# A change to a kernel

A Trainium2 kernel in Tile. Each change is traced through the code before it is run; then its result is given, and at the end why.

## The inputs

From the reference program:

~~~python
D_MODEL = 1024
BATCH = 1
SEQ = 256
DEPTH = 1
HEAD_DIM = 64
SWA_HEADS = 4
SWA_KV_HEADS = 2
SWA_WINDOW = 128
SWA_BLOCK = 128
MOBA_HEADS = 4
MOBA_BLOCK = 256
MOBA_TOPK = 3
MOBA_QCHUNK = 64
DN_HEADS = 4
DN_HEAD_DIM = 128
DN_CONV = 4
DN_CHUNK = 64
D_FF = 2816
FFN_CONV = 3
NORM_EPS = 1e-6
NEG_INF = -1e30
SWA_Q = SWA_HEADS * HEAD_DIM
SWA_KV = SWA_KV_HEADS * HEAD_DIM
MOBA_W = MOBA_HEADS * HEAD_DIM
DN_W = DN_HEADS * DN_HEAD_DIM
MIX_WIDTH = SWA_Q + MOBA_W + DN_W
IN_SPLIT_SIZES = (SWA_Q, SWA_KV, SWA_KV, MOBA_W, MOBA_W, MOBA_W, 3 * DN_W, DN_W, DN_HEADS, DN_HEADS)
IN_WIDTH = SWA_Q + 2 * SWA_KV + 3 * MOBA_W + 4 * DN_W + 2 * DN_HEADS
kernel_name = 'hybrid_swa_moba_gdn_block'
_drawn_inputs = setup_inputs
def setup_inputs(seed: int = 0) -> dict:
    key = jax.random.key(seed)
    ks = jax.random.split(key, 16)
    f32 = jnp.float32
    def nrm(k, shape, scale):
        return jax.random.normal(k, shape, f32) * scale
    dt = jnp.exp(jax.random.uniform(ks[6], (DEPTH, DN_HEADS), f32)
                 * (math.log(0.1) - math.log(0.001)) + math.log(0.001))
    return {
        'x': nrm(ks[0], (BATCH, SEQ, D_MODEL), 1.0),
        'mix_pre_norm': 1.0 + nrm(ks[1], (DEPTH, D_MODEL), 0.05),
        'w_in': nrm(ks[2], (DEPTH, D_MODEL, IN_WIDTH), D_MODEL ** -0.5),
        'swa_sinks': nrm(ks[3], (DEPTH, SWA_HEADS), 0.5),
        'dn_conv_w': nrm(ks[4], (DEPTH, DN_CONV, 3 * DN_W), DN_CONV ** -0.5),
        'dn_a_log': jnp.log(jax.random.uniform(ks[5], (DEPTH, DN_HEADS), f32, 1.0, 16.0)),
        'dn_dt_bias': dt + jnp.log(-jnp.expm1(-dt)),
        'dn_norm': 1.0 + nrm(ks[7], (DEPTH, DN_HEAD_DIM), 0.05),
        'w_out': nrm(ks[8], (DEPTH, MIX_WIDTH, D_MODEL), MIX_WIDTH ** -0.5),
        'mix_post_norm': 1.0 + nrm(ks[9], (DEPTH, D_MODEL), 0.05),
        'ffn_pre_norm': 1.0 + nrm(ks[10], (DEPTH, D_MODEL), 0.05),
        'w_up': nrm(ks[11], (DEPTH, D_MODEL, 2 * D_FF), D_MODEL ** -0.5),
        'ffn_conv_w': nrm(ks[12], (DEPTH, FFN_CONV, 2 * D_FF), FFN_CONV ** -0.5),
        'ffn_conv_b': nrm(ks[13], (DEPTH, 2 * D_FF), 0.02),
        'w_down': nrm(ks[14], (DEPTH, D_FF, D_MODEL), D_FF ** -0.5),
        'ffn_post_norm': 1.0 + nrm(ks[15], (DEPTH, D_MODEL), 0.05),
    }
def setup_inputs(seed=0):
    import zlib
    import numpy as np
    out = dict(_drawn_inputs(seed))
    spreads = {}
    factors = {'ffn_conv_b': 3.456}
    for name, (base, spread) in spreads.items():
        noise = np.random.default_rng([zlib.crc32(name.encode()), seed]).standard_normal(out[name].shape)
        drawn = base * np.exp(spread * noise) if base else spread * noise
        out[name] = __import__('jax').numpy.asarray(drawn.astype(out[name].dtype))
    for name, factor in factors.items():
        out[name] = (out[name] * factor).astype(out[name].dtype)
    return out
~~~

## The kernel

This version passes the check below. Parts that the changes do not touch are left out, as marked.

~~~python
from contextlib import ExitStack
import concourse.bass as bass
import concourse.tile as tile
from concourse import mybir
from concourse._compat import with_exitstack
F32 = mybir.dt.float32
F32R = mybir.dt.float32r
I32 = mybir.dt.int32
AF = mybir.ActivationFunctionType
ALU = mybir.AluOpType
AX = mybir.AxisListType
P = 128
S = 256
NT = S // P
D = 1024
KT = D // P
H = 4
FF = 2816
NP = FF // P
EPS = 1e-6
BIG = 1e30
N_GDN = 12
N_ATT = 7
W_BVA = 392
PRM = 48 + 44 * 4 + 1
C_ID, C_U, C_MC, C_LV = 0, 128, 256, 384
C_AB = C_LV + 6 * 32
C_SL = C_AB + 512
C_W = C_SL + 4
HL = 6
CH_M = 1024
NEWT = 0
PLAN = """
g0 x g1 g2 G g3 n d0 a0 a1 d1 k g4 i a2 g5 p0 g6 g7 I2 A1 v1 I3 g8 g9 I4 g10 I5 j A0 g11 v0 J r0 r1 q z0 c z1 X C o0 o1 a3 a4 a5 t1 a6 t0 p1 v2 t2 t3 v3
"""
CH_F = 256
FL = 6
TM = 3
BORD = "00 01 02 10 11 12 20 21 22 30 31 32"
WARM = 12
CH_B = W_BVA
WO = "40 41 50 51 60 00 10 20 30 70 u u 610 710 010 110 210 310 | 611 711 011 111 | 211 311"
LATE = 5
SP = [0, 0, 4, 4]
@with_exitstack
def hybrid_block(ctx: ExitStack, tc, a):
    nc = tc.nc
    V, A, G, T = nc.vector, nc.scalar, nc.gpsimd, nc.tensor
    cp = ctx.enter_context(tc.tile_pool(name="cp", bufs=1))
    wp = ctx.enter_context(tc.tile_pool(name="wp", bufs=3))
    ps = ctx.enter_context(tc.tile_pool(name="ps", bufs=4, space=bass.MemoryType.PSUM))
    def mm(name):
        return ps.tile([P, 512], F32, tag="mm", name=name)
    def sm(name):
        return ps.tile([P, 512], F32, tag="sm", name=name)
    def v4(t):
        return t.rearrange("p (h c) -> p h c", h=H)
    def hs(t, h):
        return t[:, h * P:(h + 1) * P]
    def newton(pool, w, n, name):
        r = pool.tile([P, n], F32, tag=f"nr{n}", name=f"{name}_r")
        V.tensor_scalar(r.bitcast(I32), w.bitcast(I32), -0.5, 1597463007.0 - 2.0 ** 22 - 2.0 ** 31, ALU.mult, ALU.add)
        t = pool.tile([P, n], F32, tag=f"nt{n}", name=f"{name}_t")
        for _ in range(3):
            if NEWT == 0:
                V.tensor_tensor(t, r, r, ALU.mult)
                V.tensor_tensor(t, t, w, ALU.mult)
                V.scalar_tensor_tensor(r, t, 1.5, r, ALU.subtract, ALU.mult)
            elif NEWT == 1:
                G.tensor_tensor(t, r, r, ALU.mult)
                G.tensor_tensor(t, t, w, ALU.mult)
                V.scalar_tensor_tensor(r, t, 1.5, r, ALU.subtract, ALU.mult)
            else:
                G.tensor_tensor(t, r, r, ALU.mult)
                G.tensor_tensor(t, t, w, ALU.mult)
                G.tensor_scalar(t, t, 1.5, None, ALU.subtract)
                G.tensor_tensor(r, t, r, ALU.mult)
        return r
    def rms_scale(pool, parts, name, meanwhile=None):
        w0 = pool.tile([P, 1], F32, tag="nw0", name=f"{name}_w0")
        V.tensor_scalar(w0, parts[0], -0.5 / D, -0.5 * EPS, ALU.mult, ALU.add)
        w = pool.tile([P, 1], F32, tag="nw", name=f"{name}_w")
        V.scalar_tensor_tensor(w, parts[1], -0.5 / D, w0, ALU.mult, ALU.add)
        s = pool.tile([P, 1], F32, tag="ns", name=f"{name}_s")
        A.activation(s, w, AF.Sqrt, scale=-2.0)
        if meanwhile:
            meanwhile()
        r = pool.tile([P, 1], F32, tag="nr", name=f"{name}_r")
        V.reciprocal(r, s)
        t = pool.tile([P, 1], F32, tag="nt", name=f"{name}_t")
        V.tensor_scalar(t, r, r, w, ALU.mult, ALU.mult)
        V.scalar_tensor_tensor(r, t, 1.5, r, ALU.add, ALU.mult)
        return r
    def warm(pool, func, src, name):
        t = pool.tile([P, 1], F32, name=name)
        A.activation(t, src, func, scale=0.0)
    def two(pool, tag, name):
        return [pool.tile([P, 1], F32, tag=f"{tag}{j}", name=f"{name}{j}") for j in range(2)]
    def load(src, name):
        w = src.shape[1] * (src.shape[2] if len(src.shape) == 3 else 1)
        raw = wp.tile([P, 2048], F32, tag="raw", name=f"{name}_raw")
        nc.sync.dma_start(raw[:, :w], src)
        return raw
    def split(raw, c, step, name, chunk=1024, pool=None, tag="", bufs=None):
        pool, bufs = pool or wp, bufs or HL
        hi = pool.tile([P, 1024], F32R, tag=f"{tag}hi", bufs=bufs, name=f"{name}_hi{c}")
        lo = pool.tile([P, 1024], F32R, tag=f"{tag}lo", bufs=bufs, name=f"{name}_lo{c}")
        for b in range(0, step, chunk):
            e = min(b + chunk, step)
            A.copy(hi[:, b:e], raw[:, c + b:c + e])
            V.tensor_tensor(lo[:, b:e], raw[:, c + b:c + e], hi[:, b:e].bitcast(F32), ALU.subtract)
        return hi, lo
    def load_split(src, w, name, *rest, raw=None):
        raw = load(src, name) if raw is None else raw
        step = w // 2 if w > 1024 else w
        return [split(raw, c, step, name, *rest) for c in range(0, w, step)]
    def split_evac(hi, lo, src, scale=None):
        if scale is None:
            return A.copy(hi, src), V.tensor_tensor(lo, src, hi.bitcast(F32), ALU.subtract)
        return (A.activation(hi, src, AF.Copy, scale=scale),
                V.scalar_tensor_tensor(lo, src, scale, hi.bitcast(F32), ALU.mult, ALU.subtract))
    cst = cp.tile([P, C_W], F32, name="cst")
    prm = cp.tile([P, PRM], F32, name="prm")
    row = cp.tile([P, 12], F32, name="row")
    xt = [cp.tile([P, D], F32, name=f"xt{n}") for n in range(NT)]
    zero = cp.tile([P, 1], F32, name="zero")
    G.memset(zero, 0.0)
    bias = cst[:, C_AB:C_AB + 512].rearrange("p (g c) -> p g c", g=2)
    qsc = cst[:, C_SL:C_SL + 4]
    ident = cst[:, C_ID:C_ID + P]
    umat = cst[:, C_U:C_U + P]
    cw = prm[:, 0:48].rearrange("p (c w) -> p c w", w=4)
    fw = prm[:, 48:48 + 176].rearrange("p (c w) -> p c w", w=4)
    dnn = prm[:, PRM - 1:PRM]
    sinks, alog, dtb = row[:, 0:4], row[:, 4:8], row[:, 8:12]
    hT_hi = cp.tile([P, KT, S], F32R, name="hT_hi")
    hT_lo = cp.tile([P, KT, S], F32R, name="hT_lo")
    mT_hi = cp.tile([P, KT, S], F32R, name="mT_hi")
    mT_lo = cp.tile([P, KT, S], F32R, name="mT_lo")
    def norm_transpose(src, r, w, xn, n, name):
        pts = []
        for j in range(2):
            c = slice(j * 512, (j + 1) * 512)
            V.scalar_tensor_tensor(xn[:, c], src[:, c], r, w[j], ALU.mult, ALU.mult)
            pts.append(sm(f"{name}_p{n}{j}"))
            for q in range(4):
                T.transpose(hs(pts[j], q), xn[:, (4 * j + q) * P:(4 * j + q + 1) * P], ident)
        return pts
    def h_evac(pts, n, j):
        ks, ts = slice(4 * j, 4 * j + 4), slice(n * P, (n + 1) * P)
        pt = v4(pts[j])
        A.copy(hT_hi[:, ks, ts], pt)
        V.tensor_tensor(hT_lo[:, ks, ts], pt, hT_hi[:, ks, ts].bitcast(F32), ALU.subtract)
    def passes(hi, lo, hhi, hlo):
        return ((hi, hhi), (hi, hlo), (lo, hhi))
    def proj_cm(pt, w):
        hi, lo = w
        i = 0
        for k in range(KT):
            for x, h in passes(hi, lo, hT_hi, hT_lo):
                T.matmul(pt[:, :S], x[:, k * P:(k + 1) * P], h[:, k, :], start=(i == 0), stop=(i == 3 * KT - 1))
                i += 1
    def proj_tm(pt, ws, n, wd):
        i = 0
        for k in range(KT):
            (hi, lo), c = ws[k // 2], k % 2 * wd
            for x, h in passes(hi, lo, hT_hi, hT_lo):
                T.matmul(pt[:, :wd], h[:, k, n * P:(n + 1) * P], x[:, c:c + wd],
                         start=(i == 0), stop=(i == 3 * KT - 1))
                i += 1
    with ExitStack() as mctx:
        mp = mctx.enter_context(tc.tile_pool(name="mp", bufs=1))
        kp = mctx.enter_context(tc.tile_pool(name="kp", bufs=2))
        pre = mp.tile([P, KT], F32, name="pre")
        nc.scalar.dma_start(pre, a["pre"])
        ones = mp.tile([P, P], F32, name="ones")
        G.memset(ones, 1.0)
        fx = [mp.tile([P, 2 * (S + W_BVA)], F32, tag=t, name=f"fx{k}") for k, t in enumerate(("R", "gb", "DL", "L"))]
        for k in range(KT // 2):
            nc.sync.dma_start(fx[k], a["fx"][:, k, :])
        early = {"wg0": load(a["wg"][:, 0:2].rearrange("p t c -> p (t c)"), "wg0")}
        nc.sync.dma_start(cst[:, 0:P], a["cst"][:, 0:P])
        nc.sync.dma_start(prm, a["prm"])
        nc.sync.dma_start(row, a["row"].to_broadcast([P, 12]))
        nc.sync.dma_start(cst[:, P:], a["cst"][:, P:])
        def weights(src, c, total, per, store, name):
            if c == len(store):
                k = min(per, total - c)
                store.extend(load_split(src[:, c:c + k].rearrange("p t c -> p (t c)"), k * src.shape[2], name, CH_M,
                                        raw=early.pop(name, None)))
        R = mp.tile([P, NT, H, P], F32, tag="R", name="R")
        kT = mp.tile([P, H, S], F32, name="kT")
        qT = mp.tile([P, H, S], F32, name="qT")
        vT = mp.tile([P, H, S], F32, tag="vz", name="vT")
        Ef = mp.tile([P, 8, P], F32, name="Ef")
        gb = mp.tile([P, NT, H, P], F32, tag="gb", name="gb")
        DL = mp.tile([P, NT, H, P], F32, tag="DL", name="DL")
        L = mp.tile([P, NT * H, P], F32, tag="L", name="L")
        kd = mp.tile([P, H, P], F32, name="kd")
        kb = mp.tile([P, H, P], F32, name="kb")
        va = mp.tile([P, NT, 384], F32, name="va")
        ba = mp.tile([P, NT, 8], F32, name="ba")
        wz, wg, wa = [], [], []
        rx = mp.tile([P, NT], F32, name="rx")
        rh = mp.tile([P, NT], F32, name="rh")
        rbc = mp.tile([P, S], F32, name="rbc")
        pt = [mm(f"pb{n}") for n in range(NT)]
        with tc.manual_schedule(engines={V.engine, A.engine, T.engine}):
            warm(cp, AF.Sqrt, zero, "warm_s")
            idle = mm("idle")
            for i in range(WARM):
                T.matmul(hs(idle, i % 4), ones, ones, start=True, stop=True)
            w, sq = [], []
            for j in range(KT // 2):
                xs = fx[j][:, 0:2 * S]
                sq.append(kp.tile([P, 2 * S], F32, tag="jk", name=f"n1_sq{j}"))
                G.tensor_tensor(sq[j], xs, xs, ALU.mult)
                if 0 < j < KT // 2 - 1:
                    G.tensor_tensor(sq[j], sq[j - 1], sq[j], ALU.add)
                for k in (2 * j, 2 * j + 1):
                    x = xs[:, k % 2 * S:(k % 2 + 1) * S]
                    A.activation(hT_hi[:, k, :], x, AF.Copy, scale=pre[:, k:k + 1])
                    V.scalar_tensor_tensor(hT_lo[:, k, :], x, pre[:, k:k + 1], hT_hi[:, k, :].bitcast(F32),
                                           ALU.mult, ALU.subtract)
                w.append(split(fx[j], 2 * S, 2 * W_BVA, f"wb{j}", CH_B))
            V.tensor_tensor(sq[-1], sq[-2], sq[-1], ALU.add)
            order = BORD.split()
            for s in order:
                k, i = 2 * int(s[0]), int(s[1])
                x, h = passes(*w[k // 2], hT_hi, hT_lo)[i]
                for b in range(2):
                    for n in range(NT):
                        T.matmul(pt[n][:, :W_BVA], h[:, k + b, n * P:(n + 1) * P], x[:, b * W_BVA:(b + 1) * W_BVA],
                                 start=(s == order[0] and b == 0), stop=(s == order[-1] and b == 1))
            ss = sm("p_ss")
            for j in range(2):
                T.matmul(ss[:, :S], ones, sq[-1][:, j * S:(j + 1) * S], start=(j == 0), stop=(j == 1))
            rw = kp.tile([P, S], F32, tag="cv", name="rw")
            V.tensor_scalar(rw, ss[:, :S], -0.5 / D, -0.5 * EPS, ALU.mult, ALU.add)
            rs = kp.tile([P, S], F32, tag="th", name="rs")
            A.activation(rs, rw, AF.Sqrt, scale=-2.0)
            V.reciprocal(rbc, rs)
            V.tensor_tensor(rs, rbc, rbc, ALU.mult)
            V.tensor_tensor(rs, rs, rw, ALU.mult)
            V.scalar_tensor_tensor(rbc, rs, 1.5, rbc, ALU.add, ALU.mult)
        def token_rows():
            pr = sm("p_r")
            for n in range(NT):
                T.transpose(hs(pr, n), rbc[:, n * P:(n + 1) * P], ident)
            V.tensor_copy(rx, pr[:, :NT * P].rearrange("p (n c) -> p n c", n=NT)[:, :, 0])
            G.tensor_scalar(rh, rx, 0.5, None, ALU.mult)
            for n in range(NT):
                V.tensor_scalar(ba[:, n, :], pt[n][:, 384:392], rx[:, n:n + 1], None, ALU.mult)
                A.activation(va[:, n, :], pt[n][:, :384], AF.Copy, scale=rx[:, n:n + 1])
        def x_rows():
            for n in range(NT):
                nc.sync.dma_start(xt[n], a["x"][n * P:(n + 1) * P, :])
        def gdn(c):
            weights(a["wg"], c, N_GDN, 2, wg, f"wg{c}")
            pt = mm(f"pg{c}")
            proj_cm(pt, wg[c])
            m = kp.tile([P, S], F32, tag="cm", name=f"cm{c}")
            V.tensor_tensor(m, pt[:, :S], rbc, ALU.mult)
            t = kp.tile([P, S], F32, tag="cv", name=f"cv{c}")
            A.activation(t, m, AF.Copy, scale=cw[:, c, 3:4])
            for s in range(1, 4):
                V.scalar_tensor_tensor(t[:, s:], m[:, :S - s], cw[:, c, 3 - s:4 - s], t[:, s:],
                                       ALU.mult, ALU.add)
            th = kp.tile([P, S], F32, tag="th", name=f"th{c}")
            A.activation(th, t, AF.Tanh, scale=0.5)
            V.scalar_tensor_tensor((kT, qT, vT)[c // 4][:, c % 4, :], th, 1.0, t, ALU.add, ALU.mult)
        aT = mp.tile([P, N_ATT, S], F32, name="aT")
        def att(c):
            weights(a["wa"], c, N_ATT, 2, wa, f"wa{c}")
            pt = mm(f"pa{c}")
            proj_cm(pt, wa[c])
            if c in (0, 1, 3, 4):
                i = c if c < 2 else c - 1
                V.scalar_tensor_tensor(aT[:, c, :], pt[:, :S], qsc[:, i:i + 1], rbc, ALU.mult, ALU.mult)
            else:
                V.tensor_tensor(aT[:, c, :], pt[:, :S], rbc, ALU.mult)
        ident_r = mp.tile([P, P], F32R, name="ident_r")
        mask_r = mp.tile([P, P], F32R, name="mask_r")
        dn5 = mp.tile([P, 1], F32, name="dn5")
        nsk = mp.tile([P, H], F32, name="nsk")
        def gt(name, pool=kp):
            return pool.tile([P, NT, H], F32, name=name)
        beta, g = gt("g_beta", mp), gt("g_g", mp)
        gc = mp.tile([P, 2, NT, H], F32, name="gc")
        kd_e = mp.tile([P, H], F32, name="kd_e")
        eg1 = mp.tile([P, H], F32, name="eg1")
        def gates():
            G.tensor_copy(ident_r, ident)
            G.tensor_copy(mask_r, cst[:, C_MC:C_MC + P])
            y, th, ab, ex = gt("g_y"), gt("g_th"), gt("g_ab"), gt("g_ex")
            G.tensor_tensor(y, ba[:, :, 4:8], dtb.unsqueeze(1).to_broadcast([P, NT, H]), ALU.add)
            A.activation(th, ba[:, :, 0:4], AF.Tanh, scale=0.5)
            G.tensor_scalar(beta, th, 0.5, 0.5, ALU.mult, ALU.add)
            V.scalar_tensor_tensor(ab, y, -1.0, y, ALU.mult, ALU.min)
            A.activation(ex, ab, AF.Exp)
            ea = kp.tile([P, H], F32, name="g_ea")
            A.activation(ea, alog, AF.Exp)
            s1, s2, po = gt("g_s1"), gt("g_s2"), gt("g_po")
            G.tensor_scalar(s1, ex, 2.0, None, ALU.add)
            V.reciprocal(s1, s1)
            G.tensor_tensor(s1, ex, s1, ALU.mult)
            G.tensor_tensor(s2, s1, s1, ALU.mult)
            G.tensor_scalar(po, s2, 1.0 / 15, None, ALU.mult)
            for d in (13, 11, 9, 7, 5, 3):
                V.scalar_tensor_tensor(po, po, 1.0 / d, s2, ALU.add, ALU.mult)
            V.scalar_tensor_tensor(po, po, 1.0, s1, ALU.add, ALU.mult)
            G.tensor_scalar(y, y, 0.0, None, ALU.max)
            V.scalar_tensor_tensor(po, po, 2.0, y, ALU.mult, ALU.add)
            V.scalar_tensor_tensor(g, po, -1.0, ea.unsqueeze(1).to_broadcast([P, NT, H]), ALU.mult, ALU.mult)
            V.tensor_copy(gb, g.unsqueeze(3).to_broadcast([P, NT, H, P]))
            pc = sm("p_gc")
            g8 = g.rearrange("p n h -> p (n h)")
            T.matmul(pc[:, 0:8], umat, g8, start=True, stop=True)
            T.matmul(pc[:, 8:16], ones, g8, start=True, stop=True)
            V.tensor_copy(gc.rearrange("p a n h -> p (a n h)"), pc[:, :16])
            kd_in = kp.tile([P, H], F32, name="kd_in")
            G.tensor_tensor(kd_in, gc[:, 1, 0], gc[:, 0, 0], ALU.subtract)
            A.activation(kd_e, kd_in, AF.Exp)
            A.activation(eg1, gc[:, 0, 1], AF.Exp)
        def decays(n):
            pg = sm(f"p_gr{n}")
            T.matmul(pg, ident_r, mask_r.unsqueeze(1).to_broadcast([P, H, P]), start=True, stop=False)
            for h in range(H):
                T.matmul(hs(pg, h), gb[:, n, h, :], umat, start=False, stop=(h == H - 1))
            for h in range(H):
                A.activation(DL[:, n, h, :], hs(pg, h), AF.Exp, bias=gc[:, 0, n, h:h + 1], scale=-1.0)
        ssk = mp.tile([P, NT * H], F32, name="ssk")
        bk = mp.tile([P, 8], F32, name="bk")
        bp = mp.tile([P, 8], F32, name="bp")
        hb = mp.tile([P, 8], F32, name="hb")
        kbs = mp.tile([P, H], F32, name="kbs")
        def keys():
            pks = []
            for n in range(NT):
                pk = sm(f"p_kt{n}")
                pks.append(pk)
                for h in range(H):
                    T.transpose(hs(pk, h), kT[:, h, n * P:(n + 1) * P], ident)
                for h in range(H):
                    j = kp.tile([P, P], F32, tag="junk", name=f"jk{n}{h}")
                    A.activation(j, hs(pk, h), AF.Square, accum_out=ssk[:, n * H + h:n * H + h + 1])
            rw = kp.tile([P, 8], F32, name="rk_w")
            G.tensor_scalar(rw, ssk, 0.5, 2 * EPS, ALU.mult, ALU.add)
            rk = newton(kp, rw, 8, "rk")
            G.tensor_tensor(bk, beta.rearrange("p n h -> p (n h)"), rk, ALU.mult)
            G.tensor_tensor(bp, bk, rk, ALU.mult)
            for n in range(NT):
                pG = sm(f"p_G{n}")
                for h in range(H):
                    kk = kT[:, h, n * P:(n + 1) * P]
                    T.matmul(hs(pG, h), kk, kk, start=True, stop=True)
                for h in range(H):
                    s = n * H + h
                    V.scalar_tensor_tensor(L[:, s, :], hs(pG, h), bp[:, s:s + 1], DL[:, n, h, :],
                                           ALU.mult, ALU.mult)
            G.tensor_scalar(hb, bk, 0.5, None, ALU.mult)
            V.scalar_tensor_tensor(kbs, bp[:, 4:8], -1.0, eg1, ALU.mult, ALU.mult)
            for h in range(H):
                A.activation(kd[:, h, :], hs(pks[0], h), AF.Copy, scale=kd_e[:, h:h + 1])
                A.activation(kb[:, h, :], hs(pks[1], h), AF.Copy, scale=kbs[:, h:h + 1])
        lv = cst[:, C_LV:C_LV + 6 * 32].rearrange("p (m c) -> p m c", m=6)
        Q = [slice(32 * q, 32 * q + 32) for q in range(4)]
        inv = dict(Ef=Ef)
        def lvb(i):
            return lv[:, i:i + 1, :].to_broadcast([P, 8, 32])
        def blk(tag, name, bufs=2):
            return kp.tile([P, 8, 32], F32, tag=tag, bufs=bufs, name=name)
        def c8(t):
            return t[:, :256].rearrange("p (s c) -> p s c", s=8)
        def inv1():
            Ef = inv["Ef"]
            G.memset(Ef, 0.0)
            D64 = inv["D64"] = mp.tile([64, 8, 64], F32, tag="qd", name="D64")
# ... lines 379 to 385 left out
            M = blk("Mb", "M1")
            V.tensor_tensor(M, Lc, lvb(1), ALU.mult)
            Dc = inv["D"] = blk("Dc", "Dc1")
            V.tensor_tensor(Dc, lvb(0), M, ALU.subtract)
            Ec = inv["E"] = blk("Ec", "Ec1", 1)
            V.transpose(Ec, Dc)
        def inv2(i):
            Dc, Ec = inv["D"], inv["E"]
            M = blk("Mb", f"M{i}")
            V.tensor_tensor(M, inv["Lc"], lvb(i), ALU.mult)
            pY = sm(f"p_Y{i}")
            for s in range(8):
                for sl in Q:
                    T.matmul(pY[sl, s * 32:s * 32 + 32], M[sl, s, :], Ec[sl, s, :], start=True, stop=True)
            Y = blk("Yc", f"Y{i}", 1)
            A.copy(Y, c8(pY))
            pD = sm(f"p_D{i}")
            for s in range(8):
                for sl in Q:
                    T.matmul(pD[sl, s * 32:s * 32 + 32], Y[sl, s, :], Dc[sl, s, :], start=True, stop=True)
            Dn = inv["D"] = blk("Dc", f"Dc{i}")
            V.tensor_tensor(Dn, Dc, c8(pD), ALU.subtract)
            En = inv["E"] = blk("Ec", f"Ec{i}", 1)
            V.transpose(En, Dn)
        def inv32():
            Dc, Ec, Ef, D64 = inv["D"], inv["E"], inv["Ef"], inv["D64"]
            pY = sm("p_Y32")
            for t in range(2):
                up, dn = Q[2 * t], Q[2 * t + 1]
                for s in range(8):
                    T.matmul(pY[up, s * 32:s * 32 + 32], L[dn, s, up], Ec[dn, s, :], start=True, stop=True)
            Y = blk("Yc", "Y32", 1)
            V.tensor_copy(Y[Q[0]], c8(pY)[Q[0]])
# ... lines 419 to 424 left out
            for sl in Q[:2]:
                A.copy(D64[sl, :, sl], Dc[sl])
            pE = sm("p_E32")
            for t in range(2):
                up = Q[2 * t]
                for s in range(8):
                    T.matmul(pE[up, s * 32:s * 32 + 32], Dc[up, s, :], Y[up, s, :], start=True, stop=True)
            for s in range(8):
                T.matmul(pE[32:64, s * 32:s * 32 + 32], Y[0:32, s, :], Dc[0:32, s, :], start=True, stop=True)
            pEv = c8(pE)
            V.tensor_scalar(Ef[64:96, :, 96:128], pEv[64:96], -1.0, None, ALU.mult)
            A.mul(D64[32:64, :, 0:32], pEv[32:64], -1.0)
            V.tensor_scalar(Ef[0:32, :, 32:64], pEv[0:32], -1.0, None, ALU.mult)
        def inv64():
            Ef, D64 = inv["Ef"], inv["D64"]
            pY = sm("p_Y64")
            for s in range(8):
                T.matmul(pY[0:64, s * 64:s * 64 + 64], L[64:128, s, 0:64], Ef[64:128, s, 64:128],
                         start=True, stop=True)
            Y64 = mp.tile([64, 8, 64], F32, name="Y64")
            A.copy(Y64, pY[0:64].rearrange("p (s c) -> p s c", s=8))
            pE = sm("p_E64")
            for s in range(8):
                T.matmul(pE[0:64, s * 64:s * 64 + 64], D64[:, s, :], Y64[:, s, :], start=True, stop=True)
            A.mul(Ef[0:64, :, 64:128], pE[0:64].rearrange("p (s c) -> p s c", s=8), -1.0)
        ssq = mp.tile([P, 8], F32, name="ssq_q")
        def intra(n):
# ... lines 452 to 463 left out
            for h in range(H):
                j = kp.tile([P, P], F32, tag="junk", name=f"jq{n}{h}")
# ... lines 466 to 468 left out
        def qdec():
            pg = sm("p_grow")
            for h in range(H):
                T.matmul(hs(pg, h), gb[:, 1, h, :], umat, start=True, stop=True)
            qd = inv["qd"] = mp.tile([P, H, P], F32, tag="qd", name="qd")
            A.activation(qd.rearrange("p h c -> p (h c)"), pg, AF.Exp)
            V.tensor_tensor(qd, qd, qT[:, :, P:2 * P], ALU.mult)
        def rhs(n):
            pv = sm(f"p_vt{n}")
            for h in range(H):
                T.transpose(hs(pv, h), vT[:, h, n * P:(n + 1) * P], ident)
            for h in range(H):
                s = n * H + h
                A.activation(R[:, n, h, :], hs(pv, h), AF.Copy, scale=hb[:, s:s + 1])
        def chunk0():
            Ef = inv["Ef"]
            Yt = inv["Yt"] = mp.tile([P, NT, H, P], F32, tag="gb", name="Yt")
            ws_ = mp.tile([P, 2, H, P], F32, tag="L", name="w1St")
# ... lines 487 to 499 left out
        def chunk1():
            Ef, Yt, w1, St = inv["Ef"], inv["Yt"], inv["w1"], inv["St"]
            py = sm("p_y1")
            for h in range(H):
                T.matmul(hs(py, h), Ef[:, H + h, :], R[:, 1, h, :], start=True, stop=False)
                T.matmul(hs(py, h), w1[:, h, :], St[:, h, :], start=False, stop=True)
            A.copy(Yt[:, 1], v4(py))
        zg = mp.tile([P, NT, H, P], F32, tag="vz", name="zg")
        def zgate(n):
            for c in range(0, KT, 4):
                if n == 0:
                    wz.extend(load_split(a["wz"][:, c:c + 4].rearrange("p k c -> p (k c)"), 2048, f"wz{c}", CH_M))
            pz = mm(f"pz{n}")
            proj_tm(pz, wz, n, 512)
            zt = kp.tile([P, 512], F32, tag="jk", name=f"zt{n}")
            A.activation(zt, pz, AF.Tanh, scale=rh[:, n:n + 1])
            V.scalar_tensor_tensor(zg[:, n].rearrange("p h c -> p (h c)"), zt, 1.0, pz, ALU.add, ALU.mult)
        sso = mp.tile([P, 8], F32, name="sso")
        def outs(n):
            Yt, St, qd = inv["Yt"], inv["St"], inv["qd"]
            po = sm(f"p_o{n}")
            for h in range(H):
                if n:
                    T.matmul(hs(po, h), qd[:, h, :], St[:, h, :], start=True, stop=False)
                T.matmul(hs(po, h), DL[:, n, h, :], Yt[:, n, h, :], start=(n == 0), stop=True)
            for h in range(H):
                s = n * H + h
                j = kp.tile([P, P], F32, tag="junk", name=f"jo{s}")
                A.activation(j, hs(po, h), AF.Square, accum_out=sso[:, s:s + 1])
            fv = kp.tile([P, H], F32, tag="fv", name=f"fv{n}")
            V.scalar_tensor_tensor(fv, sso[:, n * H:n * H + H], 0.5 / P, ssq[:, n * H:n * H + H], ALU.mult, ALU.add)
            f = newton(kp, fv, H, f"f{n}")
            V.tensor_scalar(f, f, rx[:, n:n + 1], None, ALU.mult)
            for h in range(H):
                V.scalar_tensor_tensor(zg[:, n, h, :], hs(po, h), f[:, h:h + 1], zg[:, n, h, :], ALU.mult, ALU.mult)
        def gdn_out(h):
            pt = sm(f"p_ot{h}")
            for n in range(NT):
                T.transpose(hs(pt, n), zg[:, n, h, :], ident)
            split_evac(mT_hi[:, 4 + h, :], mT_lo[:, 4 + h, :], pt[:, :S], dn5)
        soft = {}
        def qk(grp, h):
            if grp == 0:
                return h % 2, 2, 64 * (h // 2)
            return 3 + h // 2, 5 + h // 2, 64 * (h % 2)
        def probs(grp):
            pr = kp.tile([P, H, 384], F32, tag="pr", name=f"pr{grp}", bufs=1)
            nm = kp.tile([P, H, 2], F32, tag="nm", name=f"nm{grp}")
            den = kp.tile([P, H, 2], F32, tag="den", name=f"den{grp}")
            soft[grp] = pr, den
            for h in range(H):
                qi, ki, r = qk(grp, h)
                pt = sm(f"ps{grp}{h}")
                T.matmul(pt[:, 0:128], aT[r:r + 64, qi, 0:128], aT[r:r + 64, ki, 0:128], start=True, stop=True)
                T.matmul(pt[:, 128:384], aT[r:r + 64, qi, 128:256], aT[r:r + 64, ki, 0:256], start=True, stop=True)
                b = bias[:, grp, :]
                for n, (o0, o1, b0) in enumerate(((0, 128, 128), (128, 384, 0))):
                    V.tensor_tensor_reduce(out=pr[:, h, o0:o1], in0=pt[:, o0:o1], in1=b[:, b0:256],
                                           scale=2.0 ** -(2 * h + 1 + grp),
                                           scalar=(nsk[:, h:h + 1] if grp == 0 else BIG), op0=ALU.add, op1=ALU.min,
                                           accum_out=nm[:, h, n:n + 1])
                    A.activation(pr[:, h, o0:o1], pr[:, h, o0:o1], AF.Exp, bias=nm[:, h, n:n + 1],
                                 scale=-1.0, accum_out=den[:, h, n:n + 1])
            if grp == 0:
                es = kp.tile([P, H, 2], F32, name="es")
                V.tensor_tensor(es, nm, sinks.unsqueeze(2).to_broadcast([P, H, 2]), ALU.add)
                A.activation(es, es, AF.Exp)
                V.tensor_tensor(den, den, es, ALU.add)
            V.reciprocal(den, den)
            for h in range(H):
                V.tensor_scalar(pr[:, h, 0:128], pr[:, h, 0:128], den[:, h, 0:1], None, ALU.mult)
                V.tensor_scalar(pr[:, h, 128:384], pr[:, h, 128:384], den[:, h, 1:2], None, ALU.mult)
        def att_out(grp, hp):
            pr = soft[grp][0]
            pv = sm(f"pv{grp}{hp}")
            for hh in range(2):
                h = 2 * hp + hh
                pp = sm(f"pp{grp}{h}")
                T.transpose(pp[:, 0:128], pr[:, h, 0:128], ident)
                T.transpose(pp[:, 128:256], pr[:, h, 128:256], ident)
                T.transpose(pp[:, 256:384], pr[:, h, 256:384], ident)
                pT = kp.tile([P, 384], F32, tag="pT", name=f"pT{grp}{h}")
                A.copy(pT, pp[:, :384])
                vc = (h // 2) * 64 if grp == 0 else 128 + h * 64
                o = slice(64 * hh, 64 * hh + 64)
                T.matmul(pv[o, 0:256], va[:, 0, vc:vc + 64], pT[:, 0:256], start=True, stop=False)
                T.matmul(pv[o, 128:256], va[:, 1, vc:vc + 64], pT[:, 256:384], start=False, stop=True)
            kt = 2 * grp + hp
            split_evac(mT_hi[:, kt, :], mT_lo[:, kt, :], pv[:, :S])
        def consts():
            G.tensor_scalar(dn5, dnn, 0.5, None, ALU.mult)
            G.tensor_scalar(nsk, sinks, -1.0, None, ALU.mult)
        steps = dict(g=gdn, a=att, z=zgate, G=gates, d=decays, k=keys, i=inv1, I=inv2, j=inv32, J=inv64,
                     A=intra, q=qdec, r=rhs, c=chunk0, C=chunk1, o=outs, t=gdn_out, p=probs,
                     x=token_rows, X=x_rows,
                     v=lambda x: att_out(x // 2, x % 2), n=consts)
        for step in PLAN.split():
            steps[step[0]](*(int(x) for x in [step[1:]] if x))
        den = soft[1][1]
    fp = ctx.enter_context(tc.tile_pool(name="fp", bufs=1, reuse_waits="tile"))
    fk = ctx.enter_context(tc.tile_pool(name="fk", bufs=2, reuse_waits="tile"))
    def load_up(i):
        return load_split(a["wu"][i], 2048, f"wu{i}", CH_F if i < TM else 1024, *((fp, "f", FL) if i != TM else ()))
    wu, wd = [], []
    def load_down(i):
        wd.extend(load_split(a["wd"][:, i:i + 2].rearrange("p k c -> p (k c)"), 2048, f"wd{i}", 1024 if i else CH_F))
    def down_acc(acc, w, m, n, j, first, last):
        ms, c = slice(n * P, (n + 1) * P), slice(j * 512, (j + 1) * 512)
        for i, (x, y) in enumerate(passes(*w, *m)):
            T.matmul(acc[n][j], y[:, ms], x[:, c], start=(first and i == 0), stop=(last and i == 2))
    warm(cp, AF.Sqrt, den[:, H - 1, 1:2], "warm0")
    pm = [[mm(f"pm{n}{j}") for j in range(2)] for n in range(NT)]
    wo = {}
    seen = [[0] * 2 for _ in range(NT)]
    def w_out(steps):
        for st in steps.split():
            if st == "u":
                wu.append(load_up(len(wu)))
                continue
            k, n = int(st[0]), int(st[1])
            if k not in wo:
                c0 = k - k % 2
                wo[c0], wo[c0 + 1] = load_split(a["wo"][:, c0:c0 + 2].rearrange("p k c -> p (k c)"), 2048, f"wo{c0}", CH_M)
            for j in (int(st[2]),) if st[2:] else range(2):
                down_acc(pm, wo[k], (mT_hi[:, k, :], mT_lo[:, k, :]), n, j, seen[n][j] == 0, seen[n][j] == KT - 1)
                seen[n][j] += 1
    w_out(WO.split("|")[0])
    wrow = fp.tile([P, 2, D], F32, name="wrow")
    nc.sync.dma_start(wrow, a["post"].to_broadcast([P, 2, D]))
    halves = (slice(0, 512), slice(512, 1024))
    def post_sq(pt, sq, name, j):
        jk = fk.tile([P, 512], F32, tag="jk", name=f"{name}jk{j}")
        A.activation(jk, pt[j], AF.Square, accum_out=sq[j])
    def post_w(pt, wr, dst, j):
        V.tensor_tensor(dst[:, halves[j]], pt[j], wr[:, halves[j]], ALU.mult)
# ... lines 635 to 637 left out
    def up_tokens(i, n):
        pt = mm(f"pt{i}{n}")
        for j in range(2):
            hi, lo = wu[i][j]
            for s, (x, h) in enumerate(((hi, hT_hi), (lo, hT_hi), (hi, hT_lo))):
                for k in range(4):
                    T.matmul(pt[:, :256], h[:, 4 * j + k, n * P:(n + 1) * P], x[:, k * 256:(k + 1) * 256],
                             start=(j + s + k == 0), stop=(j + s + k == 6))
        tm_up[i, n] = pt
    def up_tokens_out(i, n):
        ev = fk.tile([P, 256], F32, name=f"tu{i}{n}", bufs=1)
        A.copy(ev, tm_up[i, n][:, :256])
        tm_up[i, n] = ev
    pu = {}
    def up_products(i):
        if i >= len(wu):
            wu.append(load_up(i))
        for j in range(2):
            c = 2 * i + j
            pt = sm(f"pu{c}")
            if i >= TM:
                proj_cm(pt, wu[i][j])
            else:
                for n in range(NT):
                    T.transpose(hs(pt, n), tm_up[i, n][:, j * P:(j + 1) * P], ident)
            pu[c] = pt
    def up_gate(i):
        us = []
        for j in range(2):
            c = 2 * i + j
            t = fk.tile([P, S], F32, tag=f"u{j}", name=f"u{c}")
            A.activation(t, pu[c][:, :S], AF.Identity, scale=fw[:, c, 2:3], bias=fw[:, c, 3:4])
            for s in range(1, 3):
                V.scalar_tensor_tensor(t[:, s:], pu[c][:, :S - s], fw[:, c, 2 - s:3 - s], t[:, s:], ALU.mult, ALU.add)
            us.append(t)
        ge = fk.tile([P, S], F32, tag="ge", name=f"ge{i}")
        A.activation(ge, us[0], AF.Gelu_apprx_tanh)
        V.tensor_tensor(ge, ge, us[1], ALU.mult)
        ghi, glo = mT_hi[:, i % KT, :], mT_lo[:, i % KT, :]
        ends[:] = split_evac(ghi, glo, ge)
        gT[i] = (ghi, glo)
    x2 = [fp.tile([P, D], F32, name=f"x2{n}") for n in range(NT)]
    sqm = [two(fk, "sq", f"msq{n}") for n in range(NT)]
    sq2 = [two(fk, "sr", f"n2_sq{n}") for n in range(NT)]
    xw = [fk.tile([P, D], F32, tag="big", name=f"xw{n}") for n in range(NT)]
    wpre = [wrow[:, 1, c] for c in halves]
    def resid(n, meanwhile=None, then=None):
        r = rms_scale(fk, sqm[n], f"m{n}", meanwhile)
        for j, c in enumerate(halves):
            V.scalar_tensor_tensor(x2[n][:, c], x2[n][:, c], r, xt[n][:, c], ALU.mult, ALU.add)
            jk = fk.tile([P, 512], F32, tag="jk", name=f"n2_j{n}{j}")
            A.activation(jk, x2[n][:, c], AF.Square, accum_out=sq2[n][j])
        return rms_scale(fk, sq2[n], f"n2{n}", then)
    spread = []
    if len(wu) < TM:
        raw = load(a["wu"][TM - 1], f"wu{TM - 1}")
        pieces = [(fp.tile([P, 1024], F32R, tag="fhi", bufs=FL, name=f"wux_hi{c}"),
                   fp.tile([P, 1024], F32R, tag="flo", bufs=FL, name=f"wux_lo{c}")) for c in range(2)]
# ... lines 696 to 698 left out
    def some(n):
        for _ in range(min(n, len(spread))):
            hi, lo, src = spread.pop(0)
            A.copy(hi, src)
            V.tensor_tensor(lo, src, hi.bitcast(F32), ALU.subtract)
# ... lines 704 to 744 left out
    py = [[mm(f"py{n}{j}") for j in range(2)] for n in range(NT)]
    def down(i, ns=range(NT), js=range(2)):
        if i == len(wd):
            load_down(i)
        for n in ns:
            for j in js:
                down_acc(py, wd[i], gT[i], n, j, i == 0, i == NP - 1)
# ... lines 752 to 764 left out
    with tc.manual_schedule(engines={V.engine, A.engine, T.engine}):
# ... lines 766 to 774 left out
        for n in range(NT):
            ot = fk.tile([P, D], F32, tag="big", name=f"ot{n}")
            sq = two(fk, "sq", f"fsq{n}")
            def weigh(j):
                post_w(py[n], wlast, ot, j)
# ... lines 780 to 790 left out
    def cm(w, cols):
        t = w[:, cols].reshape(KT, P, -1, P)
        return np.ascontiguousarray(t.transpose(1, 2, 0, 3).reshape(P, -1, D))
    def tm(w):
        return np.ascontiguousarray(w.reshape(-1, P, w.shape[1]).transpose(1, 0, 2))
    def pp(v):
        return v.reshape(-1, P).T
# ... lines 798 to 833 left out
def kernel(**inputs):
    import concourse.bacc as _bacc
    from concourse.bass_utils import run_bass_kernel_spmd as _run
    arrays = _pack(inputs)
    nc = _bacc.Bacc("TRN2", target_bir_lowering=False, num_devices=1)
    a = {n: nc.dram_tensor(n, v.shape, mybir.dt.from_np(v.dtype), kind="ExternalInput").ap() for n, v in arrays.items()}
    a["out"] = nc.dram_tensor("out", (S, D), F32, kind="ExternalOutput").ap()
    with tile.TileContext(nc) as tc:
        hybrid_block(tc, a)
    r = _run(nc, [arrays], core_ids=[0])
    return r.results[0]["out"].reshape(1, S, D)
~~~

## The check

Each version is built for the chip and then run in the instruction-level simulator with its race detector on. The run must end, and the outputs must be finite and agree with the reference within bounds. A version can fail by a data race, a semaphore race, a deadlock, NaN or inf, wrong values, a read of memory that it has not written, or a refusal by the build. The simulator fills memory that was never written with NaN and refuses most reads of bytes that still belong to an earlier tile. Tile gives a tile its slot at its first write; tiles of one tag take their slots in the order in which the code first writes them, while other ready work may be reordered; a deadlock over slots is found when the kernel is built. The race detector takes semaphore waits and drains, with what follows from them, as order. Queue order serves between TensorE's matmuls and transposes, except in the row-tile case below; on another engine it does not order a compute instruction's write after an earlier compute instruction's read, whatever the distance. It also counts as data races, when nothing orders them, two engines on one PSUM bank and 32-partition quadrant, reads included; two matmuls from different row tiles of one tiling mode into one bank and quadrant; and two Pool instructions in which different Q7 cores both read or both write the same 16 partitions, the cores being counted from each operand's start partition. A wait on an engine's compute instruction covers its earlier compute instructions. Most reads of SBUF or PSUM bytes last written under another tensor's name are refused, padding included.

## Change 1, to the kernel above

~~~diff
--- before.py
+++ after.py
@@ -31,7 +31,7 @@
 CH_M = 1024
 NEWT = 0
 PLAN = """
-g0 x g1 g2 G g3 n d0 a0 a1 d1 k g4 i a2 g5 p0 g6 g7 I2 A1 v1 I3 g8 g9 I4 g10 I5 j A0 g11 v0 J r0 r1 q z0 c z1 X C o0 o1 a3 a4 a5 t1 a6 t0 p1 v2 t2 t3 v3
+g0 x g1 g2 G g3 n d0 a0 a1 d1 k g4 i a2 g5 p0 g6 g7 I2 A1 v1 I3 g8 g9 I4 g10 I5 j A0 g11 v0 J r0 r1 q z0 c z1 C o0 o1 a3 a4 a5 t1 a6 t0 p1 v2 t2 t3 v3
 """
 CH_F = 256
 FL = 6
@@ -179,6 +179,8 @@
         for k in range(KT // 2):
             nc.sync.dma_start(fx[k], a["fx"][:, k, :])
         early = {"wg0": load(a["wg"][:, 0:2].rearrange("p t c -> p (t c)"), "wg0")}
+        for n in range(NT):
+            nc.sync.dma_start(xt[n], a["x"][n * P:(n + 1) * P, :])
         nc.sync.dma_start(cst[:, 0:P], a["cst"][:, 0:P])
         nc.sync.dma_start(prm, a["prm"])
         nc.sync.dma_start(row, a["row"].to_broadcast([P, 12]))
@@ -210,20 +212,34 @@
             idle = mm("idle")
             for i in range(WARM):
                 T.matmul(hs(idle, i % 4), ones, ones, start=True, stop=True)
-            w, sq = [], []
+            w = []
             for j in range(KT // 2):
                 xs = fx[j][:, 0:2 * S]
-                sq.append(kp.tile([P, 2 * S], F32, tag="jk", name=f"n1_sq{j}"))
-                G.tensor_tensor(sq[j], xs, xs, ALU.mult)
-                if 0 < j < KT // 2 - 1:
-                    G.tensor_tensor(sq[j], sq[j - 1], sq[j], ALU.add)
                 for k in (2 * j, 2 * j + 1):
                     x = xs[:, k % 2 * S:(k % 2 + 1) * S]
                     A.activation(hT_hi[:, k, :], x, AF.Copy, scale=pre[:, k:k + 1])
                     V.scalar_tensor_tensor(hT_lo[:, k, :], x, pre[:, k:k + 1], hT_hi[:, k, :].bitcast(F32),
                                            ALU.mult, ALU.subtract)
                 w.append(split(fx[j], 2 * S, 2 * W_BVA, f"wb{j}", CH_B))
-            V.tensor_tensor(sq[-1], sq[-2], sq[-1], ALU.add)
+            weights(a["wg"], 0, N_GDN, 2, wg, "wg0")
+            sq1 = mp.tile([P, 2, NT], F32, name="sq1")
+            for n in range(NT):
+                for j in range(2):
+                    jk = kp.tile([P, 512], F32, tag="jk", name=f"n1_j{n}{j}")
+                    A.activation(jk, xt[n][:, j * 512:(j + 1) * 512], AF.Square, accum_out=sq1[:, j, n:n + 1])
+            rw = kp.tile([P, NT], F32, name="rw")
+            V.tensor_scalar(rw, sq1[:, 0], -0.5 / D, -0.5 * EPS, ALU.mult, ALU.add)
+            V.scalar_tensor_tensor(rw, sq1[:, 1], -0.5 / D, rw, ALU.mult, ALU.add)
+            rs = kp.tile([P, NT], F32, name="rs")
+            A.activation(rs, rw, AF.Sqrt, scale=-2.0)
+            V.reciprocal(rx, rs)
+            V.tensor_tensor(rs, rx, rx, ALU.mult)
+            V.tensor_tensor(rs, rs, rw, ALU.mult)
+            V.scalar_tensor_tensor(rx, rs, 1.5, rx, ALU.add, ALU.mult)
+            dg = kp.tile([P, NT, P], F32, name="dg")
+            for n in range(NT):
+                V.tensor_scalar(dg[:, n, :], ident, rx[:, n:n + 1], None, ALU.mult)
+            V.tensor_scalar(rh, rx, 0.5, None, ALU.mult)
             order = BORD.split()
             for s in order:
                 k, i = 2 * int(s[0]), int(s[1])
@@ -232,29 +248,14 @@
                     for n in range(NT):
                         T.matmul(pt[n][:, :W_BVA], h[:, k + b, n * P:(n + 1) * P], x[:, b * W_BVA:(b + 1) * W_BVA],
                                  start=(s == order[0] and b == 0), stop=(s == order[-1] and b == 1))
-            ss = sm("p_ss")
-            for j in range(2):
-                T.matmul(ss[:, :S], ones, sq[-1][:, j * S:(j + 1) * S], start=(j == 0), stop=(j == 1))
-            rw = kp.tile([P, S], F32, tag="cv", name="rw")
-            V.tensor_scalar(rw, ss[:, :S], -0.5 / D, -0.5 * EPS, ALU.mult, ALU.add)
-            rs = kp.tile([P, S], F32, tag="th", name="rs")
-            A.activation(rs, rw, AF.Sqrt, scale=-2.0)
-            V.reciprocal(rbc, rs)
-            V.tensor_tensor(rs, rbc, rbc, ALU.mult)
-            V.tensor_tensor(rs, rs, rw, ALU.mult)
-            V.scalar_tensor_tensor(rbc, rs, 1.5, rbc, ALU.add, ALU.mult)
         def token_rows():
             pr = sm("p_r")
             for n in range(NT):
-                T.transpose(hs(pr, n), rbc[:, n * P:(n + 1) * P], ident)
-            V.tensor_copy(rx, pr[:, :NT * P].rearrange("p (n c) -> p n c", n=NT)[:, :, 0])
-            G.tensor_scalar(rh, rx, 0.5, None, ALU.mult)
+                T.matmul(hs(pr, n), ones, dg[:, n, :], start=True, stop=True)
+            V.tensor_copy(rbc, pr[:, :S])
             for n in range(NT):
                 V.tensor_scalar(ba[:, n, :], pt[n][:, 384:392], rx[:, n:n + 1], None, ALU.mult)
                 A.activation(va[:, n, :], pt[n][:, :384], AF.Copy, scale=rx[:, n:n + 1])
-        def x_rows():
-            for n in range(NT):
-                nc.sync.dma_start(xt[n], a["x"][n * P:(n + 1) * P, :])
         def gdn(c):
             weights(a["wg"], c, N_GDN, 2, wg, f"wg{c}")
             pt = mm(f"pg{c}")
@@ -292,24 +293,25 @@
         def gates():
             G.tensor_copy(ident_r, ident)
             G.tensor_copy(mask_r, cst[:, C_MC:C_MC + P])
-            y, th, ab, ex = gt("g_y"), gt("g_th"), gt("g_ab"), gt("g_ex")
-            G.tensor_tensor(y, ba[:, :, 4:8], dtb.unsqueeze(1).to_broadcast([P, NT, H]), ALU.add)
+            y, th = gt("g_y"), gt("g_th")
+            ab, ex3 = (kp.tile([P, NT + 1, H], F32, name=f"g_{i}") for i in ("ab", "ex"))
+            V.tensor_tensor(y, ba[:, :, 4:8], dtb.unsqueeze(1).to_broadcast([P, NT, H]), ALU.add)
             A.activation(th, ba[:, :, 0:4], AF.Tanh, scale=0.5)
             G.tensor_scalar(beta, th, 0.5, 0.5, ALU.mult, ALU.add)
-            V.scalar_tensor_tensor(ab, y, -1.0, y, ALU.mult, ALU.min)
-            A.activation(ex, ab, AF.Exp)
-            ea = kp.tile([P, H], F32, name="g_ea")
-            A.activation(ea, alog, AF.Exp)
+            V.scalar_tensor_tensor(ab[:, 0:NT], y, -1.0, y, ALU.mult, ALU.min)
+            G.tensor_copy(ab[:, NT], alog)
+            A.activation(ex3, ab, AF.Exp)
+            ex, ea = ex3[:, 0:NT], ex3[:, NT]
             s1, s2, po = gt("g_s1"), gt("g_s2"), gt("g_po")
-            G.tensor_scalar(s1, ex, 2.0, None, ALU.add)
+            V.tensor_scalar(s1, ex, 2.0, None, ALU.add)
             V.reciprocal(s1, s1)
-            G.tensor_tensor(s1, ex, s1, ALU.mult)
-            G.tensor_tensor(s2, s1, s1, ALU.mult)
-            G.tensor_scalar(po, s2, 1.0 / 15, None, ALU.mult)
+            V.tensor_tensor(s1, ex, s1, ALU.mult)
+            V.tensor_tensor(s2, s1, s1, ALU.mult)
+            V.tensor_scalar(po, s2, 1.0 / 15, None, ALU.mult)
             for d in (13, 11, 9, 7, 5, 3):
                 V.scalar_tensor_tensor(po, po, 1.0 / d, s2, ALU.add, ALU.mult)
             V.scalar_tensor_tensor(po, po, 1.0, s1, ALU.add, ALU.mult)
-            G.tensor_scalar(y, y, 0.0, None, ALU.max)
+            V.tensor_scalar(y, y, 0.0, None, ALU.max)
             V.scalar_tensor_tensor(po, po, 2.0, y, ALU.mult, ALU.add)
             V.scalar_tensor_tensor(g, po, -1.0, ea.unsqueeze(1).to_broadcast([P, NT, H]), ALU.mult, ALU.mult)
             V.tensor_copy(gb, g.unsqueeze(3).to_broadcast([P, NT, H, P]))
@@ -319,7 +321,7 @@
             T.matmul(pc[:, 8:16], ones, g8, start=True, stop=True)
             V.tensor_copy(gc.rearrange("p a n h -> p (a n h)"), pc[:, :16])
             kd_in = kp.tile([P, H], F32, name="kd_in")
-            G.tensor_tensor(kd_in, gc[:, 1, 0], gc[:, 0, 0], ALU.subtract)
+            V.tensor_tensor(kd_in, gc[:, 1, 0], gc[:, 0, 0], ALU.subtract)
             A.activation(kd_e, kd_in, AF.Exp)
             A.activation(eg1, gc[:, 0, 1], AF.Exp)
         def decays(n):
@@ -345,10 +347,10 @@
                     j = kp.tile([P, P], F32, tag="junk", name=f"jk{n}{h}")
                     A.activation(j, hs(pk, h), AF.Square, accum_out=ssk[:, n * H + h:n * H + h + 1])
             rw = kp.tile([P, 8], F32, name="rk_w")
-            G.tensor_scalar(rw, ssk, 0.5, 2 * EPS, ALU.mult, ALU.add)
+            V.tensor_scalar(rw, ssk, 0.5, 2 * EPS, ALU.mult, ALU.add)
             rk = newton(kp, rw, 8, "rk")
-            G.tensor_tensor(bk, beta.rearrange("p n h -> p (n h)"), rk, ALU.mult)
-            G.tensor_tensor(bp, bk, rk, ALU.mult)
+            V.tensor_tensor(bk, beta.rearrange("p n h -> p (n h)"), rk, ALU.mult)
+            V.tensor_tensor(bp, bk, rk, ALU.mult)
             for n in range(NT):
                 pG = sm(f"p_G{n}")
                 for h in range(H):
@@ -591,7 +593,7 @@
             G.tensor_scalar(nsk, sinks, -1.0, None, ALU.mult)
         steps = dict(g=gdn, a=att, z=zgate, G=gates, d=decays, k=keys, i=inv1, I=inv2, j=inv32, J=inv64,
                      A=intra, q=qdec, r=rhs, c=chunk0, C=chunk1, o=outs, t=gdn_out, p=probs,
-                     x=token_rows, X=x_rows,
+                     x=token_rows,
                      v=lambda x: att_out(x // 2, x % 2), n=consts)
         for step in PLAN.split():
             steps[step[0]](*(int(x) for x in [step[1:]] if x))
~~~

### Trace

1. Hunks in order.
   - `PLAN` loses the step `X`. `g0 x g1 ...` stays at its head.
   - The `xt[n]` loads move to the sync queue, right after the `wg0` load.
   - In the manual block, `sq` on Pool, `p_ss` and the old `rw`/`rs`/`rbc` chain go. `weights(... "wg0")` moves in. New tiles are `sq1` [P,2,2] in `mp`, and `rw`, `rs` [P,2] and `dg` [P,2,128] in `kp`; `jk` gets four tiles of [P,512]. `rx` and `rh` are written here.
   - `token_rows` multiplies `ones` by `dg` into `p_r` and copies to `rbc`. `x_rows` goes.
   - `gates`: several Pool operations go to VectorE, and `ab`/`ex3` become [P,3,H] with `alog` in row 2.
   - `keys`: `rw`, `bk`, `bp` move to VectorE.
   - `steps` loses `X`.

2. `PLAN` and `steps`. Does any remaining step call the removed `X`? The new line reads `z0 c z1 C o0`, so no key is missing. `xt` is then filled by `nc.sync.dma_start(xt[n], ...)`, under the same name, long before `resid` reads it. Closed.

3. `weights` inside the manual block. `split` takes tags `hi` and `lo` with `bufs or HL` = 6. The loop makes wb0 to wb3 (4 pairs), and `wg0` has width 2048, step 1024, so 2 pairs more: 6 of 6 slots. All six are written before the `BORD` matmuls, and none waits for a slot. The next pair, from `gdn(2)`, takes the slot of wb0 after its matmuls, which come earlier in TensorE's order. `early.pop("wg0")` gives the raw tile already loaded, and `gdn(0)` then sees `len(store)` = 2, so no second load is made. There is no slot cycle.

4. The statistic. `A.activation(jk, xt[n][:, j*512:...], AF.Square, accum_out=sq1[:, j, n:n+1])` runs for (n,j) = (0,0), (0,1), (1,0), (1,1), filling all four columns. `rw` becomes -0.5(ss0+ss1)/D - 0.5·EPS, `rs` = sqrt(-2·rw), `rx` = 1/rs, then t = rx²·rw ≈ -0.5 and (t+1.5)·rx. That is a Newton step of the inverse root, per token, in the layout [token in tile, n]. The four `jk` tiles pass through two slots; each is only written by ScalarE and has no reader, so the slots come free. The operands are SBUF F32, legal on their engines.

5. `dg` and `rh`. `V.tensor_scalar(dg[:, n, :], ident, rx[:, n:n + 1], ...)` needs `cst[:, 0:P]`, whose DMA is issued outside the manual engines and depends on none of them. `dg[p,n,c]` = rx[p,n] where p = c, else 0.

6. `token_rows`. `T.matmul(hs(pr, n), ones, dg[:, n, :])` gives out[m,c] = sum over p of dg[p,n,c] = rx[c,n] on every partition m, so `V.tensor_copy(rbc, pr[:, :S])` gives the right row broadcast. The second `start=True` clears bits of the bank, not data (the Trainium skill's page on PSUM), and neither product accumulates further. The values are sound.

7. Who writes `rbc` before its first read? In the old code `V.reciprocal(rbc, rs)` and the last `scalar_tensor_tensor(rbc, ...)` stood in the manual block, ahead of every plan step. Both are removed. The only printed write that remains is the `tensor_copy` in `token_rows`, reached through `x`. The plan loop runs `for step in PLAN.split()`: trip 0 is `g0`, trip 1 is `x`, trip 2 is `g1`.

8. Trip 0 by hand: `gdn(0)` calls `weights` (no-op), `proj_cm(pt, wg[0])` with its 24 matmuls, then `V.tensor_tensor(m, pt[:, :S], rbc, ALU.mult)`. At this point `rbc` has been declared as `mp.tile([P, S], F32, name="rbc")` and nothing has written it. Can Tile move the read behind the copy of trip 1? Dependencies are traced from the access history in code order: the read comes first, and the copy becomes a write after that read, so it is ordered behind it. Reordering of ready work cannot turn the two around.

9. Could another name supply the bytes? The `rbc` tile carries the default tag of its own name, and `mp` has one buffer; no printed tile shares it. `dg` and `rx` hold the same values but are different tiles. In addition, `rbc` would get its slot only at its first write, which comes after this read. The read has no written bytes behind it: either the tracing of the read is refused, or the simulator meets unwritten memory there. The omitted lines begin in `inv1`, which is step `i`, well after `g0`, so they cannot write `rbc` in time.

10. `g1` and later, and `att`, read `rbc` after `x` and would be fine. Only c = 0 is hit: `m` for channel block 0 feeds the convolution and `kT[:, 0, :]`.

11. `gates`. `V.scalar_tensor_tensor(ab[:, 0:NT], ...)` and `G.tensor_copy(ab[:, NT], alog)` cover all three rows of `ab` before `A.activation(ex3, ab, AF.Exp)`. `ea = ex3[:, NT]` is exp(alog) with shape [P,H], as before. `po`, `s1`, `y` keep their arithmetic. `beta` is still written by Pool and read later by VectorE as a tracked dependency. No fault.

12. `keys`. `rw`, `bk`, `bp` are F32 in SBUF, all legal on VectorE; `hb` on Pool reads `bk` as a traced dependency.

13. Space. New: `dg` 2 x 1024 bytes, `sq1`, `rw`, `rs` under 200 bytes, `ab`/`ex3` slightly wider, and `g_ea` gone: about 2.2 KiB. The printed mixer tiles come to roughly 206,700 bytes: `cp` 46,432, `wp` 73,728, `mp` 58,752, `kp` 27,776. With growth that is near 209,000 against about 208 KiB, with a few blocks in omitted lines not countable. This does not show an overflow.

14. Weighing. The unwritten read of `rbc` in `g0` is certain on every schedule, because code order alone fixes it, and it comes before any other plan step. The rest of the change closes, apart from the uncounted space. Forecast: the version fails on a read of memory that nothing has written, at the first `gdn` call. A lesser chance is that the same read is reported as a builder refusal, or shows as NaN.

Verdict before the run: it reads memory that it has not written, or goes out of bounds (chance of passing: 3 in 100).

### Result

The version read memory that it had not written, or went out of bounds.

~~~text
RuntimeError: Attempt to read data for sbuf tensor rbc_115 (id: 37) accessed memory that's uninitialized
~~~

## Trying a fix

Steps 7 and 8 found this: the message's uninitialized `rbc_115` (id 37) is the `rbc` that `g0` reads. The repair must put the write of `rbc` before `gdn(0)`'s read of it. Moving `x` ahead of `g0` does so and keeps the new statistic.

~~~diff
--- before.py
+++ after.py
@@ -32,5 +32,5 @@
 NEWT = 0
 PLAN = """
-g0 x g1 g2 G g3 n d0 a0 a1 d1 k g4 i a2 g5 p0 g6 g7 I2 A1 v1 I3 g8 g9 I4 g10 I5 j A0 g11 v0 J r0 r1 q z0 c z1 C o0 o1 a3 a4 a5 t1 a6 t0 p1 v2 t2 t3 v3
+x g0 g1 g2 G g3 n d0 a0 a1 d1 k g4 i a2 g5 p0 g6 g7 I2 A1 v1 I3 g8 g9 I4 g10 I5 j A0 g11 v0 J r0 r1 q z0 c z1 C o0 o1 a3 a4 a5 t1 a6 t0 p1 v2 t2 t3 v3
 """
 CH_F = 256
~~~

`token_rows` needs only `ones`, `dg`, `rx` and the finished `pb0` and `pb1`, all written in the manual block, so `rbc` is full before `gdn(0)` reads it. No tile is added, and the failing version was built and reached the simulator, so space is unlikely to fail. `p_r` takes a free `sm` slot, and `pg0` does not displace `pb0` or `pb1`. What remains is a fault later in the run that the early stop hid, perhaps in the left-out lines. Chance of passing: 90 in 100.

The patched version passed the check.

The run confirms that the plan passes with `x` ahead of `g0`; the patched version was not run on a chip. The patch cures the fault and keeps the whole change, but gives up `g0`'s matmuls preceding `p_r`'s in code order. The `p_r` products and copy could also end the manual block, untried. "all written in the manual block" is false: `G.memset(ones, 1.0)` stands before it.

## Why change 1 failed

The rule that decides the case is the check's own: a VectorE read of memory that the version has not written, as here, fails it. Before the change, `V.reciprocal(rbc, rs)` and the `scalar_tensor_tensor` after it filled the tile inside the manual block, ahead of every plan step, so the place of `x` in the plan did not matter to `gdn`.

A chip would be harmed too, by the code itself: the `cm0` product would use whatever the SBUF bytes held, and through `th` and `t` it goes into `kT[:, 0, :]`, giving wrong values (not run).

The trace in hindsight. The forecast was right, and by the real cause. Steps 7 and 8 decided it. Step 9 left open whether the read would be refused at tracing or met in the simulator; the run showed the latter. Step 14's alternatives, a builder refusal or NaN, did not occur. The space estimate in step 13 left the tiles of the left-out lines uncounted; that the patched version, with the same tiles, passed settles that they fit. Step 1 is wrong in one point: the `xt[n]` loads do not move to the sync queue, since `x_rows` already issued them with `nc.sync.dma_start`; they only move earlier in the code. Six of six slots in step 3 and the row broadcast in step 6 hold against the code.

To carry over. When a change moves the only write of a shared tile from a preamble into a step of an ordered plan, find the first step in that plan that reads the tile and check that the write comes before it in code order.
